# A change to a kernel

A Trainium2 kernel in Tile. Each change is traced through the code before it is run; then its result is given, and at the end why.

## The inputs

From the reference program:

~~~python
D_MODEL = 1024
BATCH = 1
SEQ = 512
DEPTH = 2
GRID_W = 64
NA_HEADS = 8
NA_HEAD_DIM = 64
NA_WIDTH = NA_HEADS * NA_HEAD_DIM
NA_ROWS = 8
NA_COLS = 16
Q_BLOCK_COLS = 16
KEY_BAND_COLS = Q_BLOCK_COLS + NA_COLS
N_COL_BLOCKS = GRID_W // Q_BLOCK_COLS
F_GROUPS = 4
F_GROUP_DIM = 128
F_WIDTH = F_GROUPS * F_GROUP_DIM
IN_COLS = 3 * NA_WIDTH + F_WIDTH + 2 * D_MODEL
D_FF = 2816
RMS_EPS = 1e-6
kernel_name = "hybrid_na_fnet_macaron_encoder"
_drawn_inputs = setup_inputs
def setup_inputs(seed: int = 0) -> dict:
    key = jax.random.key(seed)
    ks = jax.random.split(key, 20)
    L, D, F = DEPTH, D_MODEL, D_FF
    def w(k, shape, fan_in, mult=1.0):
        return jax.random.normal(k, shape, jnp.float32) * (mult * fan_in ** -0.5)
    def gain(k, shape):
        return 1.0 + 0.05 * jax.random.normal(k, shape, jnp.float32)
    return {
        "x": jax.random.normal(ks[0], (BATCH, SEQ, D), jnp.float32),
        "ffn1_norm": gain(ks[1], (L, D)),
        "ffn1_w_in": w(ks[2], (L, D, 2 * F), D),
        "ffn1_w_out": w(ks[3], (L, F, D), F),
        "mix_norm": gain(ks[4], (L, D)),
        "mix_w_in": w(ks[5], (L, D, IN_COLS), D),
        "mix_gate_bias": 0.1 * jax.random.normal(ks[6], (L, 2, D), jnp.float32),
        "na_rpb": 0.5 * jax.random.normal(ks[7], (L, NA_HEADS, 2 * NA_ROWS - 1, 2 * NA_COLS - 1), jnp.float32),
        "na_w_out": w(ks[8], (L, NA_WIDTH, D), NA_WIDTH),
        "f_w_out": w(ks[9], (L, F_WIDTH, D), F_WIDTH),
        "mix_w_o": w(ks[10], (L, D, D), D),
        "ffn2_norm": gain(ks[11], (L, D)),
        "ffn2_w_in": w(ks[12], (L, D, 2 * F), D),
        "ffn2_w_out": w(ks[13], (L, F, D), F),
        "final_norm": gain(ks[14], (D,)),
    }
def setup_inputs(seed=0):
    import zlib
    import numpy as np
    out = dict(_drawn_inputs(seed))
    spreads = {}
    factors = {'mix_gate_bias': 2.792}
    for name, (base, spread) in spreads.items():
        noise = np.random.default_rng([zlib.crc32(name.encode()), seed]).standard_normal(out[name].shape)
        drawn = base * np.exp(spread * noise) if base else spread * noise
        out[name] = __import__('jax').numpy.asarray(drawn.astype(out[name].dtype))
    for name, factor in factors.items():
        out[name] = (out[name] * factor).astype(out[name].dtype)
    return out
~~~

## The kernel

This version passes the check below. Parts that the changes do not touch are left out, as marked.

~~~python
from contextlib import ExitStack, nullcontext
import numpy as np
import concourse.bass as bass
import concourse.tile as tile
from concourse import mybir
from concourse._compat import with_exitstack
F32 = mybir.dt.float32
F32R = mybir.dt.float32r
BF16 = mybir.dt.bfloat16
I32 = mybir.dt.int32
AF = mybir.ActivationFunctionType
ALU = mybir.AluOpType
AX = mybir.AxisListType
P = 128
D = 1024
T = 512
L = 2
DT = D // P
# ... lines 19 to 21 left out
ROWS, GW, CB = 8, 64, 8
NH, DH = 8, 64
EPS = 1e-6
NEG = -1.0e30
# ... lines 26 to 37 stand in the diff
CHUNK = (((0, 1, 10), (2, 3, 4, 5), (6, 7, 8, 9)), ((11, 12, 13), (14, 15, 16, 17), (18, 19, 20, 21)))
PLACE = {f: (h, c, i) for h in range(2) for c in range(3) for i, f in enumerate(CHUNK[h][c])}
def _granules():
    names, at = [], {}
    def put(*key):
        at[key] = len(names)
# ... lines 44 to 80 left out
):
    nc = tc.nc
    V, S, G, PE = nc.vector, nc.scalar, nc.gpsimd, nc.tensor
    cp = ctx.enter_context(tc.tile_pool(name="cp", bufs=1))
    sp = ctx.enter_context(tc.tile_pool(name="sp", bufs=1))
    np_ = ctx.enter_context(tc.tile_pool(name="np", bufs=1))
    wp = ctx.enter_context(tc.tile_pool(name="wp", bufs=1))
    kp = ctx.enter_context(tc.tile_pool(name="kp", bufs=1))
    pp = ctx.enter_context(tc.tile_pool(name="pp", bufs=8, space=bass.MemoryType.PSUM))
    dp = ctx.enter_context(tc.tile_pool(name="dp", bufs=2, space=bass.MemoryType.DRAM))
    uid = [0]
    def nm(s):
        uid[0] += 1
        return f"{s}_{uid[0]}"
    def slot(dt=F32, s="k", shape=(4, 256)):
        return kp.tile([P, *shape], dt, tag="k", name=nm(s), bufs=23)
    def hilo(s):
        t = slot(F32R, s, (2, T))
        return t[:, 0, :], t[:, 1, :]
    def bank(s="ps"):
        return pp.tile([P, T], F32, tag="ps", name=nm(s))
# ... lines 102 to 107 left out
    ones = cp.tile([P, 1], F32, tag="ones", name="ones")
# ... lines 109 to 113 left out
    for _ in range(WARM):
        PE.matmul(pw, warm[:, 0:P], warm, start=True, stop=True)
    class Raw:
        def __init__(self, key, n=1024, plus=None):
            self.key, self.n, self.plus, self.t = key, n, plus, None
        def load(self, parts=1):
            if self.t is None:
                self.t = raw_pool[0](self.n)
                for c in range(0, self.n, self.n // parts):
                    cs = slice(c, c + self.n // parts)
                    nc.sync.dma_start(out=self.t[:, cs], in_=wst[GRAN_AT[self.key]][:, cs])
                if self.plus:
                    G.dma_start(out=self.t, in_=wst[GRAN_AT[self.plus]][:, 0 : self.n], accum_op=ALU.add)
    class Item:
        def __init__(self, raw, add=None, neg=False, stage=0, parts=1, pieces=1, then=None, op=ALU.add, kept=False):
# ... lines 129 to 134 left out
        def prep(self):
            n = self.raw.n
            if self.kept:
                hi, lo = slot(F32R, "whi", (1024,))[:, 0:n], slot(F32R, "wlo", (1024,))[:, 0:n]
            else:
                hi = wp.tile([P, 1024], F32R, tag="whi", name=nm("whi"), bufs=3)[:, 0:n]
                lo = wp.tile([P, 1024], F32R, tag="wlo", name=nm("wlo"), bufs=3)[:, 0:n]
            t = self.raw.t
            if self.add:
                V.tensor_tensor(t, t, self.add.t, self.op)
            if self.neg:
                S.activation(hi, t, AF.Copy, scale=-1.0)
                V.scalar_tensor_tensor(lo, t, -1.0, hi.bitcast(F32), ALU.mult, ALU.subtract)
            else:
                for c in range(0, n, n // self.parts):
                    cs = slice(c, c + n // self.parts)
                    self.last = split(hi[:, cs], lo[:, cs], t[:, cs])
            if self.then:
                G.dma_start(out=t, in_=wst[GRAN_AT[self.then]][:, 0:n], accum_op=ALU.add)
            self.out = (hi, lo)
    def stage_items():
        items, st = [], 0
        def add(*a, **k):
            items.append(Item(*a, stage=st, **k))
        def strassen(s, name, idx, sizes, order, dma=False):
            r = {}
            for q, q2 in (("a", None), ("b", None), ("c", "a"), ("d", "c")):
                r[q] = [
                    Raw((s, name(q), idx, g), n, q2 and (s, name(q2), idx, g)) for g, n in enumerate(sizes)
                ]
            d2 = [Raw((s, name("d"), idx, g), n) for g, n in enumerate(sizes)]
            for m in order:
                for g in range(len(sizes)):
                    a, b, c, d = [r[q][g] for q in "abcd"]
                    if m == 1:
                        add(a, neg=True)
                    elif m == 2:
                        add(b)
                    elif m == 3:
                        add(d, None if dma else b)
                    elif m == 4:
                        add(d2[g])
                    elif m == 5:
                        add(d, then=a.key if dma else None)
                    elif m == 6:
                        add(d, None if dma else a, then=b.key if dma else None)
                    else:
                        add(c)
        def out_sizes(c):
            return (1024, 512) if c == 0 else (1024, 1024)
        def ffn(s):
            first = not items
            for g in range(4):
                add(Raw((s, "cl", g)), parts=2 if first and g < 2 else 1, pieces=2 if first and g == 0 else 1)
            for j in range(NB):
                order = (1, 2, 5, 6, 7, 3, 4) if s == (0, 1) and j == 0 else (1, 5, 6, 2, 7, 3, 4)
                strassen(s, lambda q: q, j, (1024, 1024), order)
            for order in ((1,), (2,), (5, 6, 7, 3), (4,)):
                for c in range(3):
                    strassen(s, lambda q: "o" + q, c, out_sizes(c), order)
        for l in range(L):
            ffn((l, 1))
# ... lines 197 to 204 stand in the diff
                add(Raw((s, "um", g)), Raw((s, "un", g)), op=ALU.subtract)
            for g in range(8):
                add(Raw((s, "qk", g)))
# ... lines 208 to 218 stand in the diff
            ffn((l, 2))
        return items
    class Stream:
        def __init__(self):
            self.items = stage_items()
            self.pos = self.loaded = self.prepped = 0
            self.stage = 0
        def fetch(self, to):
            n = len(self.items)
            while self.loaded < min(to, n) and self.items[self.loaded].stage <= self.stage:
                self.items[self.loaded].load()
                self.loaded += 1
# ... lines 231 to 246 stand in the diff
    ws = Stream()
    raw_pool = [None]
    def mm3(ps, lh, ll, rh, rl, start, stop, again=False):
        PE.matmul(ps, lh, rh, start=start, stop=False, skip_group_check=again)
        PE.matmul(ps, lh, rl, start=False, stop=False, skip_group_check=again)
        PE.matmul(ps, ll, rh, start=False, stop=stop, skip_group_check=again)
    def split(hi, lo, src, scale=None):
        if scale is None:
            S.activation(hi, src, AF.Copy)
            return V.tensor_tensor(lo, src, hi.bitcast(F32), ALU.subtract)
        S.activation(hi, src, AF.Copy, scale=scale)
        return V.scalar_tensor_tensor(lo, src, scale, hi.bitcast(F32), ALU.mult, ALU.subtract)
    def small(s, n=8):
        return sp.tile([P, 8], F32, tag=s, name=nm(s), bufs=2)[:, 0:n]
# ... lines 261 to 265 left out
        for _ in range(3):
# ... lines 267 to 272 left out
    class Norm:
# ... lines 274 to 283 left out
        def squares(self, i, j, bs=(0, 1)):
            for tb in [2 * j + b for b in bs]:
                junk = sp.tile([P, T], BF16, tag="junk", name=nm("junk"), bufs=2)
                k = 4 * i + tb
                S.activation(junk, x[:, tb, i * T : (i + 1) * T], AF.Square, accum_out=self.ssq[:, k : k + 1])
# ... lines 289 to 292 left out
        def given(self, i, k, src):
# ... lines 294 to 296 left out
            for j in range(2):
                if (i, j) not in self.raw:
                    self.raw[i, j] = slot(F32, "xr")
                V.tensor_scalar(self.raw[i, j][:, k, :], src[:, j * 256 : (j + 1) * 256], g, None, ALU.mult)
        def later(self, *quads):
            self.due += quads
        def settle(self):
# ... lines 304 to 309 stand in the diff
            raw = self.raw[i, j] = slot(F32, "xr")
            for k2 in range(2):
                tr = bank("tr").rearrange("p (a b) -> p a b", a=2)
                for k in range(2):
                    d = (4 * i + 2 * k2 + k) * P
                    for b in range(2):
                        src = self.xn[2 * j + b] if self.mix else x[:, 2 * j + b, :]
                        PE.transpose(tr[:, k, b * P : (b + 1) * P], src[:, d : d + P], ident)
# ... lines 318 to 333 stand in the diff
        def inverse(self, tb):
            a, b = self.ssq[:, tb : tb + 1], self.ssq[:, 4 + tb : 5 + tb]
            e, f = small("e", 1), small("ef", 1)
            V.tensor_scalar(e, a, 1.0 / D, EPS, ALU.mult, ALU.add)
            V.tensor_scalar(f, e, -0.5, None, ALU.mult)
# ... lines 339 to 349 left out
        def roots(self, a, n):
            ms, self.r, t = small("ms", n), small("r", n), small("rt", n)
            V.tensor_tensor(ms, self.ssq[:, a : a + n], self.ssq[:, 4 + a : 4 + a + n], ALU.add)
            yield
            V.tensor_scalar(ms, ms, 1.0 / D, EPS, ALU.mult, ALU.add)
            yield
            yield from rsqrt(ms, self.r, t)
# ... lines 357 to 360 left out
    def product(ps, acts, kts, start, stop=True, again=False, hook=None, by_block=False):
        h, l, off = acts
        i = 0
        if by_block:
            w = [ws.next() for _ in range((len(kts) + 1) // 2)]
            for b in range(2):
                for i, kt in enumerate(kts):
                    c, z = slice(off + b * P, off + (b + 1) * P), slice(i % 2 * T, (i % 2 + 1) * T)
# ... lines 369 to 374 stand in the diff
            n = min(2, len(kts) - i)
            wh = wh.rearrange("p (a b) -> p a b", b=T)
            wl = wl.rearrange("p (a b) -> p a b", b=T)
            for b in range(2):
                for k in range(n):
                    c = slice(off + b * P, off + (b + 1) * P)
                    lh, ll = h[:, kts[i + k], c], l[:, kts[i + k], c]
                    mm3(
                        ps[b], lh, ll, wh[:, k, :], wl[:, k, :], start and i + k == 0,
                        stop and i + k == len(kts) - 1, again,
                    )
            if hook and i == 0:
                hook()
            i += n
    def product_T(ps, acts, start, again=False):
        h, l, off = acts
        for g in range(2):
            wh, wl = [z.rearrange("p (a b c) -> p a b c", a=2, c=P) for z in ws.next()]
            for cb in range(4):
                to = ps[cb // 2][:, cb % 2 * 256 : cb % 2 * 256 + 256]
                for k in range(2):
                    kt = 2 * g + k
                    mh, ml = h[:, kt, off : off + 256], l[:, kt, off : off + 256]
                    first = start and kt == 0
# ... lines 399 to 404 left out
    def parts(src, s):
        h, l = slot(F32R, s + "h"), slot(F32R, s + "l")
        split(h, l, src)
        return h, l, 0
# ... lines 409 to 417 left out
    def stage_ffn(norm, nxt, late):
        hx, lx = norm.h, norm.l
        at = {}
# ... lines 421 to 451 left out
        raw = norm.raw
# ... lines 453 to 458 left out
        first = norm.idx == 0
        if not first:
            norm.rstd()
        with tc.manual_schedule(engines={mybir.EngineType.DVE, mybir.EngineType.Activation}) if first else nullcontext():
# ... lines 463 to 478 left out
        acts = {
            1: (hx[0], lx[0], 0), 2: (hx[1], lx[1], 0), 3: (hx[1], lx[1], 256), 4: (hx[0], lx[0], 256),
            5: t1, 6: t2, 7: t3,
        }
# ... lines 483 to 517 left out
        def update(ps, i, j, sign, bs=(0, 1)):
            for b in bs:
                v = x[:, 2 * j + b, i * T : (i + 1) * T]
                V.scalar_tensor_tensor(v, ps[b], 0.5 * sign, v, ALU.mult, ALU.add)
# ... lines 522 to 533 left out
        made = {}
        def make(i):
            if i < len(steps) and i not in made:
                m, c, f = steps[i]
                made[i] = hl(f(), c, f"c{m}")
# ... lines 539 to 551 left out
        for jb in range(NB):
            f0 = 2 + 4 * jb
            if first and jb == 0:
                with tc.manual_schedule(engines={mybir.EngineType.DVE, mybir.EngineType.Activation}):
# ... lines 556 to 560 left out
                    s1 = snap(pa)
# ... lines 562 to 566 left out
            else:
                pa, pb, s1, sb = two(jb)
# ... lines 569 to 580 left out
            times(z2, [sb[:, 0, :], sb[:, 1, :]], 1)
            if jb == NB - 1:
                make(0)
                make(1)
# ... lines 585 to 602 stand in the diff
            )
            if i == 0:
                settle_at()
# ... lines 606 to 613 stand in the diff
            if i == 6 and not late and not nxt.mix:
                nxt.quad(0, 0)
            if m == 4 and c == 1:
                update(ps[1], 1, 0, 1)
# ... lines 618 to 641 left out
            elif late:
# ... lines 643 to 645 left out
                ):
# ... lines 647 to 672 left out
                    scaled(nxt, 0)
                    for _ in chain[1]:
                        pass
                    scaled(nxt, 1, 0)
                    whole(nxt, 1, 1)
# ... lines 678 to 685 stand in the diff
        c = slice(0, D) if i is None else slice(i * T, (i + 1) * T)
        return ob[tb][:, c], x[:, tb, c], gf[0][:, c], out[:, tb, c]
    def gained(tb, i):
        if tb not in ob:
            ob[tb] = slot(F32, "o", (D,))
        o_, v, g, _ = half(tb, i)
        V.tensor_tensor(o_, v, g, ALU.mult)
    def scaled(norm, tb, i=None):
        o_, _, _, to = half(tb, i)
        S.activation(o_, o_, AF.Copy, scale=norm.inv[tb])
        (S if i is not None else nc.sync).dma_start(out=to, in_=o_)
    def whole(norm, tb, i):
        o_, v, g, to = half(tb, i)
# ... lines 699 to 704 stand in the diff
        dfs = mp.tile([P, 2, 2, KC + HALF], F32R, tag="dft", name=nm("dft"), bufs=1)
        fc = mp.tile([P, C_N], F32R, tag="fc", name=nm("fc"), bufs=1)
        hx, lx = norm.h, norm.l
        xs = [(norm.h[i][:, k, :], norm.l[i][:, k, :]) for i in range(2) for k in range(4)]
        def wide(w):
            for k in range(2):
                c = slice(k * T, (k + 1) * T)
                yield w[0][:, c], w[1][:, c]
        def proj_T():
            ps = bank()
            wh, wl = ws.next()
            for kt in range(DT):
# ... lines 717 to 773 stand in the diff
            for g, kts in enumerate(UK):
                wh, wl = [z.rearrange("p (a b) -> p a b", b=UC) for z in ws.next()]
                for n, kt in enumerate(kts):
                    i, k = divmod(kt, 4)
                    for b in range(2):
                        c = slice(b * P, (b + 1) * P)
                        mm3(
                            ps[b][:, 0:UC], hp[i][0][:, k, c], hp[i][1][:, k, c], wh[:, n, :], wl[:, n, :],
                            kt == 0, kt == DT - 1,
# ... lines 783 to 788 stand in the diff
            V.tensor_tensor(t[32:34, 0:UC], px[0:2, 0:UC], t[0:2, 0:UC].bitcast(F32), ALU.subtract)
            ux.append(t)
            for b in range(2):
                t = slot(F32R, "ue", (2, UC))
                split(t[:, 0, :], t[:, 1, :], ps[b][:, 0:UC])
                ue.append(t)
            ps = pair("uo")
            for g in range(2):
                wh, wl = [z.rearrange("p (a b) -> p a b", b=HALF) for z in ws.next()]
                for b in range(2):
                    c = slice(b * P, (b + 1) * P)
                    for k in range(4):
                        mm3(
                            ps[b][:, 0:HALF], hm[g][0][:, k, c], hm[g][1][:, k, c], wh[:, k, :], wl[:, k, :],
                            g == 0 and k == 0, g == 1 and k == 3,
                        )
            for b in range(2):
# ... lines 806 to 812 stand in the diff
            for z in (0, *highs):
                S.activation(t[z : z + 4, 0:KC], ps[0:4, 0:KC], AF.Copy)
            V.tensor_tensor(t[lows : lows + 4, 0:KC], ps[0:4, 0:KC], t[0:4, 0:KC].bitcast(F32), ALU.subtract)
            return t
        def four_pos():
            alt = fc[0:34, C_K : C_K + KC]
            for gp in range(3):
                cs = slice(gp * P, (gp + 1) * P) if gp < 2 else slice(HALF, UC)
                ps = bank()
                to = ps[0 : cs.stop - cs.start, 0:KC]
# ... lines 823 to 831 left out
            for gp in range(2):
                cs = slice(gp * P, (gp + 1) * P)
                ps = bank()
                to = ps[:, 0:HALF]
# ... lines 836 to 840 left out
        def four_ch():
            px = bank()
            for gp in range(2):
                a = fc[:, C_ALT + 4 * gp : C_ALT + 4 * gp + 4]
                for z in range(2):
                    PE.matmul(px[0:4, 0:KC], a, ce[gp][:, z, :], start=gp == 0 and z == 0, stop=False)
            PE.matmul(px[0:4, 0:KC], fc[0:36, C_X4 : C_X4 + 4], cx[0][0:36, 0:KC], start=False, stop=True)
            p64.append(low_rows(px, "p64", 64, (32,)))
            for gp in range(2):
                ps = bank()
# ... lines 851 to 876 stand in the diff
            (qh, ql), (kh, kl) = q[hp], k[hp]
            ps = [bank(), bank()]
            for jj in range(2):
                j = 2 * pr + jj
                ks = slice(BAND[j] * 64, BAND[j] * 64 + 256)
                qs = slice(j * P, (j + 1) * P)
                for i, (a, b) in enumerate(((qh, kh), (qh, kl), (ql, kh))):
                    for e in range(2):
                        r = slice(64 * e, 64 * e + 64)
                        PE.matmul(
                            ps[e][:, jj * 256 : (jj + 1) * 256], a[r, qs], b[r, ks], start=i == 0, stop=i == 2
                        )
            s_ = [tmp(s="s"), tmp(s="s")]
# ... lines 890 to 912 stand in the diff
            for jj in range(2):
                pt = bank()
                for e in range(2):
                    for c in range(2):
                        PE.transpose(
# ... lines 918 to 920 left out
                hi, lo = hilo("p")
# ... lines 922 to 924 left out
        def att_out(i, p_):
            hp, pr = divmod(i, 2)
            po = bank()
            hs = slice(hp * P, (hp + 1) * P)
            for jj in range(2):
                ph, pl = p_[jj]
                for c in range(2):
                    vh, vl = [vch[BAND[2 * pr + jj] + 2 * c][:, z, :] for z in range(2)]
                    cs = slice(c * 256, (c + 1) * 256)
                    mm3(po[:, jj * 256 : jj * 256 + 256], vh[:, hs], vl[:, hs], ph[:, cs], pl[:, cs], c == 0, c == 1)
            oh, ol = [z.rearrange("p (r a c) -> p a r c", r=ROWS, a=4)[:, 2 * pr : 2 * pr + 2] for z in o[hp]]
# ... lines 936 to 940 left out
        def att_step(i):
            if 0 <= i - 2 < 8:
                att_out(i - 2, pt_.pop(i - 2))
            if 0 <= i - 1 < 8:
                pt_[i - 1] = att_trans(sc.pop(i - 1))
            if i < 8:
                sc[i] = att_scores(i)
        fs, ns = {}, {}
        def f_fill():
            w64 = slot(F32R, "w64", (1024,))
            G.memset(w64.bitcast(F32), 0.0)
            r64 = slot(F32, "r64", (1024,))
            nc.sync.dma_start(out=r64[0:4], in_=wst[GRAN_AT[(l, 0), "fx", 0]][0:4])
            for z in (0, 64):
                S.activation(w64[z : z + 4], r64[0:4], AF.Copy)
            V.tensor_tensor(w64[32:36], r64[0:4], w64[0:4].bitcast(F32), ALU.subtract)
            for i in range(2):
                (eh, el), (oh, ol) = ws.next(), ws.next()
                for cb in range(4):
                    if cb % 2 == 0:
                        fs[i, cb // 2] = slot(F32, "fs", (2, T))
                    pe, po = bank(), bank()
                    for gp in range(2):
                        c = slice(gp * T + cb * P, gp * T + cb * P + P)
                        mm3(pe[:, 0:KC], eh[:, c], el[:, c], pf[gp][:, 0, :], pf[gp][:, 1, :], gp == 0, False)
                    c = slice(i * T + cb * P, i * T + cb * P + P)
# ... lines 967 to 977 left out
        def n_rows(w, cb):
            ps = bank()
            for kt, (h_, l_) in enumerate(o):
                wh, wl = w[kt // 2]
                c = slice(kt % 2 * T + cb * P, kt % 2 * T + cb * P + P)
                mm3(ps, wh[:, c], wl[:, c], h_, l_, kt == 0, kt == 3)
            return ps
        def fill_n(i, w):
            for cb in range(4):
# ... lines 987 to 993 stand in the diff
                        to[:, cb, :], src[cb // 2][:, cb % 2 * 256 : cb % 2 * 256 + 256], AF.Tanh,
                        scale=0.5, bias=gb[:, l, which, 4 * i + cb : 4 * i + cb + 1],
                    )
                return to
            def arg(src, which):
                t = src.rearrange("p a (b c) -> p (a b) c", b=2)
                return tanh(t, [src[:, 0, :], src[:, 1, :]], which)
            def gated(t, y, j):
# ... lines 1002 to 1008 stand in the diff
            def with_f(t, j):
                gated(t, fs, j)
                gf[j] = t
                both(j)
            def with_n(t, j):
                if (i, 0) in ns:
# ... lines 1015 to 1021 stand in the diff
                    s1 = snap(pa)
                elif m == 5:
                    pb = pair("B")
                    product_T(pb, acts[5], True)
                    sb = snap(pb)
                elif m == 6:
                    product_T(pa, acts[6], False, again=True)
                    s2 = snap(pa)
                elif m == 2:
# ... lines 1031 to 1037 stand in the diff
                    with_f(arg(sb, 1), 1)
                elif m == 3:
                    product_T(pb, acts[3], False, again=True)
                    less(pb, s2)
                    with_n(arg(s2, 0), 1)
                else:
                    product_T(pa, acts[4], False, again=True)
# ... lines 1045 to 1051 stand in the diff
                for j in (1, 0):
                    g = ga[j][:, cb, :]
# ... lines 1054 to 1065 stand in the diff
            for z in range(2):
                src = bass.AP(
                    tensor=vd.tensor, offset=vd.offset + (b + z) * 8 * 2 * T,
                    ap=[[GW * 2 * T, ROWS], [2 * T, 8], [1, 2 * T]],
                )
                nc.sync.dma_start(out=t[64 * z : 64 * z + 64].bitcast(F32), in_=src.bitcast(F32))
# ... lines 1072 to 1096 stand in the diff
            for z in range(2):
                V.tensor_tensor(t[z], p[z], q[z], ALU.subtract)
                yield t
            V.tensor_tensor(t[0], t[0], t[1], ALU.add)
            yield t
# ... lines 1102 to 1105 left out
        def low(h, src, s):
            l_ = slot(F32R, s + "l")
            V.tensor_tensor(l_, src, h.bitcast(F32), ALU.subtract)
            return h, l_, 0
        with tc.manual_schedule(engines={mybir.EngineType.DVE, mybir.EngineType.Activation}):
# ... lines 1111 to 1118 left out
            h2 = high(t12, "t2")
            next(third)
            acts[6] = low(h2, t12, "t2")
            t3, _ = next(third)
# ... lines 1123 to 1135 stand in the diff
        merge(1, ga1, gf1, w)
        m10, m11 = ga1
        pa = pair("wA")
        product(pa, a1, K4, True)
# ... lines 1140 to 1152 left out
        product(pa, a6, K4, False, again=True)
        put(pa, 0, 1, -1)
        a4 = combo(m10, m10, m00, ALU.subtract, "m4")
        product(pa, a7, K4, False, again=True)
# ... lines 1157 to 1159 left out
        product(pb, a3, K4, False, again=True)
        put(pb, 0, 1, 1)
        nxt.squares(0, 1)
        product(pa, a4, K4, False, again=True, hook=lambda: nxt.quad(0, 1))
        put(pa, 1, 0, 1)
        nxt.squares(1, 0)
        nxt.later((1, 1), (1, 0))
    def put(ps, i, j, sign):
# ... lines 1168 to 1173 stand in the diff
        return scope_pool[0].tile([P, 1024], F32, tag="raw", name=nm("raw"), bufs=9)[:, 0:n]
    def mix_raw(n):
        return slot(F32, "raw", (1024,))[:, 0:n]
    scope_pool = [None]
    def swap_pools(kind, fetch=True):
        if scope[0]:
            scope[0].close()
        scope[0] = ExitStack()
        name = nm("stage")
# ... lines 1183 to 1191 stand in the diff
    S.dma_start(out=gb, in_=gbias)
    V.tensor_single_scalar(gb, gb, 0.5, ALU.mult)
    swap_pools(0, False)
    norm = Norm(0)
    with tc.manual_schedule(engines={mybir.EngineType.SP}):
        for kts in ((0,), (1,), (2, 3), (4, 5), (6, 7)):
            src = slot(F32, "xt", (2, T))[:, 0 : len(kts), :]
# ... lines 1199 to 1207 left out
    for l in range(L):
        nxt = Norm(3 * l + 1)
        stage_ffn(norm, nxt, False)
        norm, nxt = nxt, Norm(3 * l + 2)
        stage_mixer(l, norm, nxt)
        norm, nxt = nxt, Norm(3 * l + 3)
        stage_ffn(norm, nxt, l == L - 1)
        norm = nxt
# ... lines 1216 to 1248 left out
        _, v, u, ga, gf = np.split(wi, [1024, 1536, 2048, 3072], axis=1)
# ... lines 1250 to 1254 left out
        first, last = ug[..., 0:64], np.zeros((DT, P, 4, 64), np.float32)
# ... lines 1256 to 1267 left out
        first, last = wf[:, 0:64], np.zeros((4, 64, D), np.float32)
# ... lines 1269 to 1291 left out
    hi = _round12(a)
# ... lines 1293 to 1299 left out
    dft = np.stack(_pair(full)).reshape(2, 2, P, KC + HALF).transpose(0, 2, 1, 3)
# ... lines 1301 to 1304 left out
    for at, f in ((C_COS, np.cos), (C_SIN, np.sin)):
# ... lines 1306 to 1309 left out
        gp, a = divmod(g, 2)
# ... lines 1311 to 1316 left out
    return np.ascontiguousarray(dft), four, np.eye(P, dtype=np.float32)
# ... lines 1318 to 1325 left out
        ws = np.clip(qc - 8, 0, 48)
# ... lines 1327 to 1344 left out
    dft, four, ident = _constants()
# ... lines 1346 to 1355 left out
~~~

## The check

Each version is built for the chip and then run in the instruction-level simulator with its race detector on. The run must end, and the outputs must be finite and agree with the reference within bounds. A version can fail by a data race, a semaphore race, a deadlock, NaN or inf, wrong values, a read of memory that it has not written, or a refusal by the build. The simulator fills memory that was never written with NaN and refuses most reads of bytes that still belong to an earlier tile. Tile gives a tile its slot at its first write; tiles of one tag take their slots in the order in which the code first writes them, while other ready work may be reordered; a deadlock over slots is found when the kernel is built.

## Change 1, to the kernel above

~~~diff
--- before.py
+++ after.py
@@ -26,12 +26,14 @@
 WARM = 9
 AHEAD = 2
 ORDER = (1, 5, 2, 6, 7, 3, 4)
-FETCH = 8
+ORDER_0 = (1, 2, 5, 6, 7, 3, 4)
+FETCH = (8, 4)
 BAND = (0, 1, 3, 4)
 HALF = T // 2
 KC = HALF + 2
 UC = HALF + 4
 UK = ((0, 1, 2), (3, 4, 5), (6, 7))
+VG = (2, 3, 0, 1)
 C_COS, C_SIN, C_ALT, C_X, C_X4, C_K = 0, 256, 512, 520, 776, 780
 C_N = C_K + KC
 NB = 5
@@ -197,8 +199,8 @@
             st += 1
             s = (l, 0)
             two = (1024, 1024)
-            for g in range(4):
-                add(Raw((s, "v", g)), kept=True)
+            for g in VG:
+                add(Raw((s, "v", g)), kept=g == VG[0])
             for g in range(3):
                 add(Raw((s, "up", g), UC * len(UK[g]), (s, "uq", g)))
             for g in range(2):
@@ -208,11 +210,12 @@
             for i in range(2):
                 add(Raw((s, "fp", i), 1024, (s, "fq", i)))
                 add(Raw((s, "fp", i)), Raw((s, "fq", i)), op=ALU.subtract)
-            st += 1
+            strassen(s, lambda q: "g" + q, 0, two, ORDER_0[0:2], True)
             for g in range(2):
                 add(Raw((s, "n", 0, g)))
-            for i in range(2):
-                strassen(s, lambda q: "g" + q, i, two, ORDER, True)
+            st += 1
+            strassen(s, lambda q: "g" + q, 0, two, ORDER_0[2:], True)
+            strassen(s, lambda q: "g" + q, 1, two, ORDER, True)
             for g in range(2):
                 add(Raw((s, "n", 1, g)))
             strassen(s, lambda q: "w" + q, 0, two, ORDER, True)
@@ -231,16 +234,16 @@
         def prep(self, to):
             n = len(self.items)
             while self.prepped < min(to, n) and self.items[self.prepped].stage <= self.stage:
-                self.fetch(self.prepped + FETCH)
+                self.fetch(self.prepped + FETCH[self.stage % 2])
                 self.items[self.prepped].prep()
                 self.prepped += 1
         def enter(self, stage):
             self.stage = stage
-            self.fetch(self.prepped + FETCH)
+            self.fetch(self.prepped + FETCH[stage % 2])
         def finish_stage(self):
             self.prep(len(self.items))
-        def next(self):
-            self.prep(self.pos + 1 + AHEAD)
+        def next(self, ahead=AHEAD):
+            self.prep(self.pos + 1 + ahead)
             it = self.items[self.pos]
             self.pos += 1
             return it.out
@@ -304,6 +307,9 @@
             while self.due:
                 self.quad(*self.due.pop(0))
         def quad(self, i, j):
+            for _ in self.quad_steps(i, j, True):
+                pass
+        def quad_steps(self, i, j, whole=False):
             self.tiles(i)
             js = slice(j * 256, (j + 1) * 256)
             hq, lq = self.h[i][:, :, js], self.l[i][:, :, js]
@@ -318,16 +324,22 @@
                 for k in range(2):
                     kt = 2 * k2 + k
                     S.activation(raw[:, kt, :], tr[:, k, :], AF.Copy, scale=self.gain(4 * i + kt))
-            split(hq, lq, raw)
-        def scale(self, j):
-            with tc.high_priority():
-                for _ in self.roots(2 * j, 2):
-                    pass
+            yield
+            if whole:
+                split(hq, lq, raw)
+                return
+            S.activation(hq, raw, AF.Copy)
+            yield
+            V.tensor_tensor(lq, raw, hq.bitcast(F32), ALU.subtract)
+        def scale(self, j, i, by_dve=False):
             for b in range(2):
-                t = self.xn[2 * j + b] = slot(F32, "xn", (D,))
-                for i in range(2):
-                    c = slice(i * T, (i + 1) * T)
-                    S.activation(t[:, c], x[:, 2 * j + b, c], AF.Copy, scale=self.r[:, b : b + 1])
+                if 2 * j + b not in self.xn:
+                    self.xn[2 * j + b] = slot(F32, "xn", (D,))
+                t, v = [z[:, i * T : (i + 1) * T] for z in (self.xn[2 * j + b], x[:, 2 * j + b, :])]
+                if by_dve:
+                    V.tensor_scalar(t, v, self.r[:, b : b + 1], None, ALU.mult)
+                else:
+                    S.activation(t, v, AF.Copy, scale=self.r[:, b : b + 1])
         def gain(self, kt):
             c = self.idx * DT + kt
             return gn[:, c : c + 1]
@@ -369,6 +381,8 @@
                     wh, wl = w[i // 2]
                     last = stop and i == len(kts) - 1
                     mm3(ps[b], h[:, kt, c], l[:, kt, c], wh[:, z], wl[:, z], start and i == 0, last, again)
+                if hook and b == 0:
+                    hook()
             return
         while i < len(kts):
             wh, wl = ws.next()
@@ -585,18 +599,46 @@
             product(pa, acts[4], K4, False, again=True)
             times(z1, pa, 0)
             late_at += [(z2, 1, f0, 4), (z1, 0, f0, 4)]
+        def last_part(i, to):
+            written.append(tc.manual_schedule(engines=WRITTEN))
+            written[-1].__enter__()
+            raw_pool[0] = mix_raw
+            ws.enter(ws.stage + 1)
+            n = [list(range(len(CHUNK[0][c]))) for c in range(3)]
+            def root():
+                make(i + 2)
+                for _ in nxt.roots(2, 2):
+                    pass
+            product(to, made.pop(i), n[0], False, False, True, hook=root)
+            def scaled_half():
+                for k in (1, 0):
+                    nxt.scale(1, k)
+            product(to, made.pop(i + 1), n[1], False, False, True, hook=scaled_half)
+            update(ps[1], 1, 0, 1)
+            nxt.quad(1, 1)
+            lower = []
+            def between():
+                lower.append(nxt.quad_steps(0, 1))
+                next(lower[0])
+            product(to, made.pop(i + 2), n[2], False, True, True, by_block=True, hook=between)
+            update(to, 1, 0, 1, (0,))
+            nxt.squares(1, 0, (0,))
+            next(lower[0])
+            update(to, 1, 0, 1, (1,))
+            nxt.squares(1, 0, (1,))
+            for _ in lower[0]:
+                pass
         ps = {}
         for i, (m, c, _) in enumerate(steps):
             make(i)
             if i:
                 make(i + 1)
+            if m == 4 and nxt.mix:
+                last_part(i, ps[7])
+                break
             key = {6: 1, 4: 7}.get(m, m)
             if key not in ps:
                 ps[key] = pair(f"o{key}")
-            if m == 4 and c == 0 and nxt.mix:
-                make(i + 2)
-                ws.finish_stage()
-                swap_pools(1)
             product(
                 ps[key], made.pop(i), list(range(len(CHUNK[0][c]))), c == 0 and m in (1, 2, 3, 5, 7), c == 2,
                 m in (4, 6), by_block=late and i == len(steps) - 1,
@@ -606,8 +648,6 @@
             if m == 4 and c == 0 and not late:
                 with tc.manual_schedule(engines={mybir.EngineType.DVE, mybir.EngineType.Activation}):
                     make(i + 2)
-                    if nxt.mix:
-                        nxt.scale(1)
                     nxt.quad(1, 1)
                     nxt.quad(0, 1)
             make(i + 2)
@@ -678,8 +718,7 @@
             else:
                 update(ps[7], 1, 0, 1)
                 nxt.squares(1, 0)
-                if not nxt.mix:
-                    nxt.later((1, 0))
+                nxt.later((1, 0))
     gf = [None]
     ob = {}
     def half(tb, i=None):
@@ -699,6 +738,7 @@
         V.scalar_tensor_tensor(o_, v, norm.inv[tb], g, ALU.mult, ALU.mult)
         nc.sync.dma_start(out=to, in_=o_)
     def stage_mixer(l, norm, nxt):
+        swap_pools(1)
         mp = mix_pool[0]
         def tmp(dt=F32, s="x"):
             return mp.tile([P, T], dt, tag="tmp", name=nm(s), bufs=8)
@@ -717,57 +757,64 @@
                 c = slice(kt * P, (kt + 1) * P)
                 mm3(ps, wh[:, c], wl[:, c], *xs[kt], kt == 0, kt == DT - 1)
             return ps
-        def parted(ps, s, order, **n):
-            hi, lo = hilo(s)
-            src = ps.rearrange(f"p (r b c) -> p {order}", r=ROWS, **n)
-            hv, lv = [z.rearrange(f"p ({order}) -> p {order}", r=ROWS, **n) for z in (hi, lo)]
-            split(hv, lv, src)
-            return hi, lo
         vd = dp.tile([T, 2, T], F32R, tag="vd", name=nm("vd"))
+        hp, hm, ex = [], [], []
         def proj_V():
             pss = {}
-            w = []
-            def some(cs, g):
+            w = {}
+            def some(cs, g, first, last):
                 for k, (wh, wl) in enumerate(wide(w[g])):
                     kt = 2 * g + k
                     for c in cs:
                         lh, ll = [z[:, c * P : (c + 1) * P] for z in xs[kt]]
-                        mm3(pss[c], lh, ll, wh, wl, kt == 0, kt == DT - 1)
+                        mm3(pss[c], lh, ll, wh, wl, first and k == 0, last and k == 1)
             def done(c):
                 t = slot(F32R, "v", (2, T))
                 split(t[:, 0, :], t[:, 1, :], pss[c])
                 nc.sync.dma_start(out=vd[c * P : (c + 1) * P].bitcast(F32), in_=t.bitcast(F32))
-            norm.scale(0)
+            ws.prep(ws.pos + 3)
+            for _ in norm.roots(0, 2):
+                pass
+            norm.scale(0, 0, True)
+            norm.scale(0, 1)
             pss[2], pss[3] = bank(), bank()
-            for g in range(4):
-                w.append(ws.next())
-                some((2, 3), g)
-                if g in (1, 2):
-                    norm.quad(g - 1, 0)
+            low = []
+            for n, g in enumerate(VG):
+                w[g] = ws.next(min(AHEAD, 3 - n))
+                some((2, 3), g, n == 0, n == 3)
+                if n >= 2:
+                    low.append(norm.quad_steps(n - 2, 0))
+                    next(low[-1])
+                    next(low[-1])
+            for z in low:
+                for _ in z:
+                    pass
+            folds = [slot(F32, "ht"), slot(F32, "ht")]
+            for i in range(2):
+                a, b, t = norm.raw[i, 0], norm.raw[i, 1], folds[i]
+                V.tensor_tensor(t[:, :, 1:HALF], a[:, :, 1:HALF], b[:, :, HALF - 1 : 0 : -1], ALU.add)
+                V.tensor_copy(t[:, :, 0:1], a[:, :, 0:1])
+                hp.append(parts(t, "hp"))
             done(2)
             done(3)
-            fold()
             pss[0], pss[1] = bank(), bank()
-            for g in range(4):
-                some((0, 1), g)
+            for n, g in enumerate(VG[::-1]):
+                some((0, 1), g, n == 0, n == 3)
+                if n == 0:
+                    for i in range(2):
+                        e = sp.tile([P, 4, 2], F32R, tag=f"ex{i}", name=nm("ex"), bufs=1)
+                        for z, src in enumerate((hx, lx)):
+                            S.activation(e[:, :, z : z + 1], src[i][:, :, HALF : HALF + 1], AF.Copy)
+                        ex.append(e)
+                if n in (0, 1):
+                    ws.prep(ws.pos + 1 + n)
+                if n > 1:
+                    a, b = norm.raw[n - 2, 0], norm.raw[n - 2, 1]
+                    V.tensor_tensor(a[:, :, 1:HALF], a[:, :, 1:HALF], b[:, :, HALF - 1 : 0 : -1], ALU.subtract)
+                    hm.append(parts(a, "hm"))
+            ws.prep(ws.pos + 3)
             done(0)
             done(1)
-        hp, hm, ex = [], [], []
-        def fold():
-            for i in range(2):
-                a, b = norm.raw[i, 0], norm.raw[i, 1]
-                e = slot(F32R, "ex", (4, 2))
-                for z, src in enumerate((hx, lx)):
-                    S.activation(e[:, :, z : z + 1], src[i][:, :, HALF : HALF + 1], AF.Copy)
-                ex.append(e)
-                t = slot(F32, "ht")
-                V.tensor_tensor(t[:, :, 1:HALF], a[:, :, 1:HALF], b[:, :, HALF - 1 : 0 : -1], ALU.add)
-                V.tensor_copy(t[:, :, 0:1], a[:, :, 0:1])
-                V.tensor_tensor(a[:, :, 1:HALF], a[:, :, 1:HALF], b[:, :, HALF - 1 : 0 : -1], ALU.subtract)
-                for src, to in ((t, hp), (a, hm)):
-                    h, l_ = slot(F32R, "hh"), slot(F32R, "hl")
-                    split(h, l_, src)
-                    to.append((h, l_))
         ue, uo, ux = [], [], []
         def proj_U():
             ps, px = pair("ue"), bank("ux")
@@ -783,6 +830,7 @@
                         )
                     PE.matmul(px[0:2, 0:UC], ex[i][:, k, :], wh[:, n, :], start=kt == 0, stop=False)
                     PE.matmul(px[0:2, 0:UC], ex[i][:, k, :], wl[:, n, :], start=False, stop=kt == DT - 1)
+            ws.prep(ws.pos + 2)
             t = tmp(F32R, s="ux")
             G.memset(t.bitcast(F32), 0.0)
             S.activation(t[0:2, 0:UC], px[0:2, 0:UC], AF.Copy)
@@ -806,7 +854,10 @@
                 t = slot(F32R, "uo", (2, HALF))
                 split(t[:, 0, :], t[:, 1, :], ps[b][:, 0:HALF])
                 uo.append(t)
-        ce, co, cx, pf, qf, p64 = [], [], [], [], [], []
+        ce, co, cx, p64 = [], [], [], []
+        pq = mp.tile([P, 2, 2, KC + HALF], F32R, tag="dft", name=nm("pq"), bufs=1)
+        pf = [pq[:, gp, :, 0:KC] for gp in range(2)]
+        qf = [pq[:, gp, :, KC:] for gp in range(2)]
         def low_rows(ps, s, lows, highs=()):
             t = tmp(F32R, s=s)
             G.memset(t.bitcast(F32), 0.0)
@@ -851,26 +902,27 @@
                 to = ps[:, 0:KC]
                 mm3(to, fc[:, C_COS : C_COS + P], fc[:, C_COS + P : C_COS + 2 * P], ce[gp][:, 0, :], ce[gp][:, 1, :], True, False)
                 PE.matmul(to, fc[0:36, C_X + gp * P : C_X + gp * P + P], cx[0][0:36, 0:KC], start=False, stop=True)
-                t = slot(F32R, "pf", (2, KC))
-                split(t[:, 0, :], t[:, 1, :], to)
-                pf.append(t)
+                split(pf[gp][:, 0, :], pf[gp][:, 1, :], to)
                 ps = bank()
                 to = ps[:, 0:HALF]
                 mm3(to, fc[:, C_SIN : C_SIN + P], fc[:, C_SIN + P : C_SIN + 2 * P], co[gp][:, 0, :], co[gp][:, 1, :], True, True)
-                t = slot(F32R, "qf", (2, HALF))
-                split(t[:, 0, :], t[:, 1, :], to)
-                qf.append(t)
+                split(qf[gp][:, 0, :], qf[gp][:, 1, :], to)
         o, q, k, bms = [], {}, {}, {}
         def proj_q(hp):
-            q[hp] = parted(proj_T(), "q", "b r c", b=4)
+            q[hp] = hilo("q")
+            hv, lv = [z.rearrange("p (j r c) -> p j r c", j=4, r=ROWS) for z in q[hp]]
+            split(hv, lv, proj_T().rearrange("p (r j c) -> p j r c", r=ROWS, j=4))
         def proj_k(hp):
-            k[hp] = parted(proj_T(), "k", "b r c", b=8)
+            k[hp] = hilo("k")
+            hv, lv = [z.rearrange("p (b r c) -> p b r c", b=8, r=ROWS) for z in k[hp]]
+            split(hv, lv, proj_T().rearrange("p (r b c) -> p b r c", r=ROWS, b=8))
             o.append(hilo("o"))
         def bias_for(hp):
             bms[hp] = []
             for e in range(2):
                 res = mp.tile([P, 3, 256], F32, tag="bm", name=nm("bm"), bufs=4)
                 nc.sync.dma_start(out=res, in_=near[l, 2 * hp + e])
+                G.tensor_single_scalar(res, res, DH**0.5, ALU.mult)
                 bms[hp].append(res)
         def att_scores(i):
             hp, pr = divmod(i, 2)
@@ -890,23 +942,23 @@
             nmx = sp.tile([P, 4], F32, tag="nmx", name=nm("nmx"), bufs=4)
             sm = sp.tile([P, 4], F32, tag="sm", name=nm("sm"), bufs=4)
             rs = sp.tile([P, 4], F32, tag="rs", name=nm("rs"), bufs=4)
-            for e in range(2):
-                near_ = bms[hp][e][:, pr : pr + 2, :].rearrange("p a b -> p (a b)")
-                V.scalar_tensor_tensor(s_[e], ps[e], DH**-0.5, near_, ALU.mult, ALU.add)
-                V.tensor_reduce(
-                    nmx[:, 2 * e : 2 * e + 2], s_[e].rearrange("p (a k) -> p a k", a=2), AX.X, ALU.max, negate=True
+            quarters = [(e, jj, slice(jj * 256, (jj + 1) * 256), 2 * e + jj) for e in range(2) for jj in range(2)]
+            for e, jj, c, z in quarters:
+                V.tensor_tensor_reduce(
+                    s_[e][:, c], ps[e][:, c], bms[hp][e][:, pr + jj, :], -(DH**-0.5), 3.0e38, ALU.add, ALU.min,
+                    nmx[:, z : z + 1],
                 )
-            for e in range(2):
-                for jj in range(2):
-                    c, z = slice(jj * 256, (jj + 1) * 256), 2 * e + jj
-                    S.activation(
-                        s_[e][:, c], s_[e][:, c], AF.Exp, bias=nmx[:, z : z + 1], accum_out=sm[:, z : z + 1]
-                    )
-                V.reciprocal(rs[:, 2 * e : 2 * e + 2], sm[:, 2 * e : 2 * e + 2])
-                se = s_[e].rearrange("p (a k) -> p a k", a=2)
-                V.tensor_tensor(
-                    se, se, rs[:, 2 * e : 2 * e + 2].unsqueeze(2).to_broadcast([P, 2, 256]), ALU.mult
+            for e, jj, c, z in quarters:
+                S.activation(
+                    s_[e][:, c], s_[e][:, c], AF.Exp, scale=-1.0, bias=nmx[:, z : z + 1], accum_out=sm[:, z : z + 1]
                 )
+                if jj:
+                    V.reciprocal(rs[:, 2 * e : 2 * e + 2], sm[:, 2 * e : 2 * e + 2])
+            se = s_[0].rearrange("p (a k) -> p a k", a=2)
+            V.tensor_tensor(se, se, rs[:, 0:2].unsqueeze(2).to_broadcast([P, 2, 256]), ALU.mult)
+            for jj in range(2):
+                c = slice(jj * 256, (jj + 1) * 256)
+                S.activation(s_[1][:, c], s_[1][:, c], AF.Copy, scale=rs[:, 2 + jj : 3 + jj])
             return s_
         def att_trans(s_):
             res = []
@@ -987,7 +1039,7 @@
                 if cb % 2 == 0:
                     ns[i, cb // 2] = slot(F32, "ns", (2, T))
                 S.activation(ns[i, cb // 2][:, cb % 2, :], n_rows(w, cb), AF.Copy)
-        def gate_block(i, acts, after):
+        def gate_block(i, acts, order, after, ga, gf):
             def tanh(to, src, which):
                 for cb in range(4):
                     S.activation(
@@ -1002,7 +1054,6 @@
                 for q in range(2):
                     v = t[:, 2 * q : 2 * q + 2, :]
                     V.scalar_tensor_tensor(v, v, 1.0, y[i, q][:, :, j * 256 : (j + 1) * 256], ALU.add, ALU.mult)
-            gf, ga = [None, None], [None, None]
             def both(j):
                 if (i, 0) in ns and gf[j] is not None and ga[j] is not None:
                     V.tensor_tensor(ga[j], ga[j], gf[j], ALU.add)
@@ -1015,7 +1066,7 @@
                     gated(t, ns, j)
                 ga[j] = t
                 both(j)
-            for m in ORDER:
+            for m in order:
                 if m == 1:
                     pa = pair("A")
                     product_T(pa, acts[1], True)
@@ -1031,7 +1082,10 @@
                     pc = pair("C")
                     product_T(pc, acts[2], True)
                     less(pc, s1)
-                    with_n(arg(s1, 0), 0)
+                    t = arg(s1, 0)
+                    if i == 0:
+                        yield
+                    with_n(t, 0)
                 elif m == 7:
                     product_T(pa, acts[7], False, again=True)
                     less(pa, sb)
@@ -1045,7 +1099,7 @@
                     with_f(tanh(slot(F32, "ga"), pa, 1), 0)
                 if m in after:
                     after[m]()
-            return ga, gf
+                yield
         def merge(i, ga, gf, w):
             for cb in range(4):
                 ps = n_rows(w, cb)
@@ -1054,12 +1108,13 @@
                     V.scalar_tensor_tensor(g, g, 1.0, ps[:, j * 256 : (j + 1) * 256], ALU.add, ALU.mult)
             for j in (1, 0):
                 V.tensor_tensor(ga[j], ga[j], gf[j], ALU.add)
-        proj_V()
         for z in range(2):
             tc.keep_in_program_order(G.dma_start(out=dfs[:, z], in_=dft[z]))
         tc.keep_in_program_order(G.dma_start(out=fc, in_=four))
+        proj_V()
         bias_for(0)
         proj_U()
+        S.activation(small("rt", 1), ones, AF.Exp)
         vch = {}
         for b in range(7):
             t = vch[b] = slot(F32R, "vc", (2, T))
@@ -1072,25 +1127,38 @@
         proj_q(0)
         four_pos()
         proj_k(0)
+        proj_q(1)
+        att_step(0)
         four_ch()
-        proj_q(1)
-        for hq in range(3):
-            bias_for(hq + 1)
-            att_step(2 * hq)
-            proj_k(hq + 1)
-            att_step(2 * hq + 1)
-            if hq < 2:
-                proj_q(hq + 2)
+        bias_for(1)
+        proj_k(1)
+        att_step(1)
+        proj_q(2)
+        bias_for(2)
+        att_step(2)
+        proj_k(2)
+        att_step(3)
+        proj_q(3)
+        bias_for(3)
+        att_step(4)
+        proj_k(3)
+        att_step(5)
         f_rows = f_fill()
+        acts = {1: (hx[0], lx[0], 0), 2: (hx[1], lx[1], 0), 3: (hx[1], lx[1], 256), 4: (hx[0], lx[0], 256)}
+        ga0, gf0, ga1, gf1 = [None, None], [None, None], [None, None], [None, None]
+        block = gate_block(0, acts, ORDER_0, {6: lambda: fourth()}, ga0, gf0)
         for i, n in ((6, 3), (7, 3), (8, 2)):
             for _ in range(n):
                 next(f_rows)
+            if i == 8:
+                next(block)
             att_step(i)
         for _ in f_rows:
             pass
         swap_pools(0)
+        next(block)
         att_step(9)
-        acts = {1: (hx[0], lx[0], 0), 2: (hx[1], lx[1], 0), 3: (hx[1], lx[1], 256), 4: (hx[0], lx[0], 256)}
+        written.pop().__exit__(None, None, None)
         B = {(i, j): [z[i].bitcast(F32)[:, :, j * 256 : (j + 1) * 256] for z in (hx, lx)] for i in range(2) for j in range(2)}
         def minus(p, q, s):
             t = [slot(F32, s), slot(F32, s)]
@@ -1123,13 +1191,16 @@
             w = [ws.next(), ws.next()]
             h3 = high(t3, "t3")
             acts[7] = low(h3, t3, "t3")
-        fill_n(0, w)
         def fourth():
             V.tensor_tensor(t12, B[1, 0][0], t12, ALU.subtract)
             V.tensor_tensor(t12, t12, B[1, 0][1], ALU.add)
             split(hx[0][:, :, 256:512], lx[0][:, :, 256:512], t12)
-        m00, m01 = gate_block(0, acts, {6: fourth})[0]
-        ga1, gf1 = gate_block(1, acts, {})
+        fill_n(0, w)
+        for _ in block:
+            pass
+        m00, m01 = ga0
+        for _ in gate_block(1, acts, ORDER, {}, ga1, gf1):
+            pass
         a1 = parts(m00, "m1")
         a5 = combo(m00, m00, m01, ALU.subtract, "m5")
         w = [ws.next(), ws.next()]
@@ -1168,6 +1239,8 @@
         for b in range(2):
             v = x[:, 2 * j + b, i * T : (i + 1) * T]
             V.scalar_tensor_tensor(v, ps[b], 0.5 * sign, v, ALU.mult, ALU.add)
+    written = []
+    WRITTEN = {mybir.EngineType.DVE, mybir.EngineType.Activation, mybir.EngineType.PE}
     scope = [None]
     mix_pool = [None]
     def ffn_raw(n):
@@ -1183,9 +1256,8 @@
         scope_pool[0] = scope[0].enter_context(tc.tile_pool(name=name, bufs=1, reuse_waits="tile"))
         if kind:
             mix_pool[0] = scope_pool[0]
-            raw_pool[0] = mix_raw
-        else:
-            raw_pool[0] = ffn_raw
+            return
+        raw_pool[0] = ffn_raw
         if fetch:
             ws.enter(ws.stage + 1)
     S.dma_start(out=gn, in_=gains)
~~~

### Trace

1. Hunks in diff order.
 - Constants: `ORDER_0`, `FETCH = (8, 4)` and `VG` are added.
 - Items: `v` comes in `VG` order with one kept. Gate block 0's m=1, m=2 and `n 0` move into the mixer stage.
 - Stream: the fetch depth is per stage, and `next(ahead)` takes a parameter.
 - Norm: `quad_steps` is a generator, and `scale` works per column half.
 - `product`: a hook is added in by_block.
 - `last_part`: enters `manual_schedule` for DVE, Activation and PE, sets `mix_raw` and enters the next stage.
 - `stage_mixer`: `swap_pools(1)` is at its start and `proj_V` is rewritten. `ex` moves to `sp`, `pq` shares tag `dft`, and the q/k views change.
 - Bias and softmax: bias is scaled by 8 on GpSimd, and the softmax goes through `tensor_tensor_reduce`.
 - Gate block 0 becomes a generator that starts before the pool swap. `written.pop()` follows `att_step(9)`.
 - `swap_pools(1)` no longer sets the raw pool.

2. Item order against consumption. Block 0 yields items m1, m2, n0, then 5, 6, 7, 3, 4. The code runs `next(block)` (m1), `next(block)` (m2, stopping before `with_n`), `w = [ws.next(), ws.next()]` (n0), `fill_n(0, w)`, then the rest. These agree. The second `strassen` call makes fresh Raws. Its m=5 loads d plus c and then adds a by DMA, so nothing is inherited from the first call. `FETCH[stage % 2]` gives 4 at stages 1 and 3, the mixer stages.

3. `last_part`. Chunk sizes are 3, 4, 4, so each takes two items. `made` holds i and i+1 from the loop, and `root` makes i+2. The by_block product calls `ws.next()` twice before any matmul. With N the first mixer item, the pair is N-2, N-1. The second call prepares up to N+1. N is `v` g=2, `kept`, so it takes `k` slots. N+1 takes the wp slot of N-3, already read. Three wp tiles are live, so nothing blocks. `roots(2, 2)` precedes both `scale(1, k)`, and these precede `quad(1, 1)` and the lower transposes.

4. `proj_V`. wp holds g=3, 0, 1 while g=2 is kept. `ws.next(min(AHEAD, 3 - n))` asks for 3, 4, 4, 4 items, never a fifth. The second pass visits 1, 0, 3, 2. The first extra `ws.prep` follows g=1's last read and the next follows g=0's. If rotation makes the first wait for g=3, PE still reaches g=3 without ACT or DVE, as `pss` and `xs` are ready. Start falls on the first k of n=0 and stop on the last of n=3, so the sums are complete.

5. Fold and pq. `a[:, :, 1:HALF]` meets `b` from 255 down to 1 as before, and `hp` is built before `a` is overwritten. `ex` is copied from `hx`/`lx` at column 256, which the (i, 1) quads wrote. `pq` is first written in `four_ch`, after `four_pos`. The readers of `dfs` are in left-out lines, and the printed `four_ch` matmuls use only `fc`, `ce`, `co` and `cx`.

6. Softmax. Bias times 8 plus the raw score, times -1/8, is minus the old score. The minimum of that is minus the maximum. `Exp(scale=-1.0, bias=nmx)` gives exp(s - max). The mask becomes 1e30, still finite. One operand is in PSUM and one in SBUF, which is within the one-PSUM-tensor limit that the Trainium skill's PSUM page gives VectorE. GpSimd scales only the SBUF tile `res`. `rs[:, 2:4]` is written before the two ACT copies that read it. The argument order of `tensor_tensor_reduce` is the builder's and fits this reading.

7. Attention order. `att_step(2)` needs k[1], `att_step(4)` k[2], and `att_step(6)` k[3]; each is projected first. `bm` has 4 buffers, and bias 2 comes after scores 0 and 1. Tags hold.

8. Does every two-item take inside the written-order region fit three wp buffers? The region runs to `att_step(9)` and so contains `f_fill`: `(eh, el), (oh, ol) = ws.next(), ws.next()` with default ahead 2. Let p be `fp` of i=0. `next` at p prepares to p+2. `next` at p+1 calls `prep(p + 4)`, so item p+3 (the `fp - fq` of i=1, stage 1, not kept) is prepared too. Its `whi` tile is the fourth of `bufs=3` after p, p+1, p+2. p+1 and p+2 are still unconsumed, and p is `eh`, read by `eh[:, c]` with `c = gp * T + cb * P` up to cb=3.

9. What lies behind that split? ACT's write of `whi` for p+3 must wait for PE's cb=3 matmuls, and DVE's `wlo` waits too. Both now issue as written, so every later evacuation is behind them. PE cb=0, 1, 2 write `pe, po = bank(), bank()`, six banks. Their evacuation lines are left out, but only ACT or DVE can read PSUM and be free to do it (GpSimd and DMA cannot, by the Trainium skill's PSUM page), and both are stopped.

10. Can PE reach cb=3 anyway? The drive loop is `for i, n in ((6, 3), ...)`: three `next(f_rows)`, then `att_step(6)`. The yield itself is in left-out lines, but 3+3+2 fits one per cb over eight cbs. PE then writes `att_out(4)` (bank 7), the first `pt` of `att_trans(5)` (bank 8), and the second `pt`, a ninth. `pp` has `bufs=8`. Banks 1 to 8 are freed only by ACT or DVE. PE is also held to written order, so cb=3 cannot pass `att_step(6)`. The cycle is: ACT split of p+3, then release of `eh`, then PE cb=3, then a free bank, then ACT or DVE evacuation behind the split.

11. Did this exist before? The same double `next` stood there with no written order on these engines. Evacuations could go ahead of the split and PE could choose ready work. The change removes that freedom.

12. Remaining places. For the n0 pair, `written` has already been popped and PE is free, and `fill_n` takes four single banks. `fourth` is bound before the generator reaches m=6. The new `small("rt", 1)` Exp reads `ones` only.

13. Weighing. Arithmetic and item order hold. The wp/PSUM cycle in `f_fill` follows from printed counts (3 buffers, ahead 2, 8 banks), with the one-yield-per-cb placement inferred. It would be met as a slot deadlock when the kernel is built, before any value is computed. The forecast is a deadlock, with some doubt for the unseen lines.

Verdict before the run: it deadlocks (chance of passing: 36 in 100).

### Result

The version deadlocked.

~~~text
DeadlockException: Deadlock detected!
Tile whi_771_4068 (needed by I-4071, InstActivation from kernel.py::258) is waiting for a slot of tag 'whi' of pool 'wp' (bufs=3); all of that tag's slots are held by whi_731_3851, whi_750_3956, whi_768_4062.
Tile ps_787_4160 (needed by I-4161, InstMatmult from kernel.py::969) is waiting for a slot of tag 'ps' of pool 'pp' (bufs=8); all of that tag's slots are held by ps_774_4074, ps_775_4075, ps_777_4094, ps_778_4095, ps_781_4115, ps_782_4116, ps_784_4135, ps_785_4152.
If the tiles on a line above must be live at the same time, raise bufs= for their tag or give some of them another tag.
  line 1423, in kernel: with tile.TileContext(nc) as tc:
~~~

## Trying a fix

Steps 8 to 10 found this fault. whi_771 is item p+3; whi_731, whi_750 and whi_768 are p to p+2. The ps names match cb 0 to 2, att_out(4) and one pt; ps_787 is the second pt. The second take must prepare no fourth item.

~~~diff
--- before.py
+++ after.py
@@ -1008,5 +1008,5 @@
             V.tensor_tensor(w64[32:36], r64[0:4], w64[0:4].bitcast(F32), ALU.subtract)
             for i in range(2):
-                (eh, el), (oh, ol) = ws.next(), ws.next()
+                (eh, el), (oh, ol) = ws.next(), ws.next(1)
                 for cb in range(4):
                     if cb % 2 == 0:
~~~

With ahead 1 the second take prepares only to p+2, so three wp tiles suffice and evacuations are not held behind a split. For i=1 the reused tiles have finished their reads in written order. The n0 pair can still wait on a fourth tile, but `fill_n` needs four banks beside the pair A, within eight. The main risk is a hidden shortage of the 23 `k` slots under written order; a pass is more likely than not. Chance of passing: 74 in 100.

The patched version passed the check.

The run confirms that the take at ahead 1 removes the deadlock and that no second fault was hidden, so the feared shortage of `k` slots did not show; the patched version was not run on a chip. The patch cures the fault for the check. It gives up one item of preparation ahead at the second take of each round in `f_fill`. The `n0` pair still takes two items at the default depth, and passes so.

## Why change 1 failed

A tile gets a slot only after the last use of the slot's former holder. An engine under written order can pass nothing that waits in front of it. The first is Tile's slot rule, and the message names the two tiles that wait; the second comes from the `manual_schedule` region that the change opens.

Before the change the same double `next` stood in `f_fill`, but no written order bound PE, ACT and DVE there, so evacuations could go ahead of the waiting split.

On a chip. The build stops while the instructions are being ordered, so no program exists and nothing reaches a chip.

The trace in hindsight. The forecast was right, by the real cause. Step 8 decided it, and steps 9 and 10 close the cycle.

Steps 9 and 10 rested on left-out lines for the evacuations and for one yield per cb. The held and waiting `ps` names fit three cb trips followed by `att_step(6)`, which bears that reading out. Step 6 took the operand order of `tensor_tensor_reduce` on trust; the patched version keeps that code and passes, so in the simulator it holds.

To carry over. When a change puts PE, ACT and DVE under written order, recount every prefetch inside the region. Where the tiles prepared and still to be read exceed the tag's buffers, the split waits for the last read of one of them and blocks every PSUM evacuation written after it. The build deadlocks if the reader cannot reach that last read without one of those evacuations.
